# A change to a kernel

A Trainium2 kernel in Tile. Each change is traced through the code before it is run; then its result is given, and at the end why.

## The inputs

From the reference program:

~~~python
D_MODEL = 1024
BATCH = 1
SEQ = 128
DEPTH = 2
DEC_BATCH = 1
DEC_SEQ = 1024
PAST_LEN = 128
GRID_W = 64
F32 = jnp.float32
MLA_HEADS = 8
QK_NOPE = 64
QK_ROPE = 32
QK_HEAD = QK_NOPE + QK_ROPE
V_HEAD = 64
Q_RANK = 256
KV_RANK = 128
ROPE_THETA = 10000.0
Q_BLOCK = 128
SSD_HEADS = 4
SSD_HEAD_DIM = 64
SSD_INNER = SSD_HEADS * SSD_HEAD_DIM
SSD_GROUPS = 2
SSD_STATE = 64
SSD_CONV = 5
SSD_CHUNK = 128
CM_CH = 256
CM_WIDTH = 31
D_FF = -(-8 * D_MODEL // (3 * 256)) * 256
N_MOD = 6
MLA_IN = Q_RANK + KV_RANK + QK_ROPE
SSD_XBC = SSD_INNER + 2 * SSD_GROUPS * SSD_STATE
SSD_IN = SSD_INNER + SSD_XBC + 2 * SSD_HEADS
CM_IN = 2 * CM_CH
OFF_SSD = MLA_IN
OFF_CM = MLA_IN + SSD_IN
IN_WIDTH = OFF_CM + CM_IN
MIX_WIDTH = MLA_HEADS * V_HEAD + SSD_INNER + CM_CH
kernel_name = 'hybrid_mla_ssd_conformer_dit_step'
_first_inputs = setup_inputs
_narrow_inputs = setup_inputs
~~~

The reference program's inputs, by name, type and shape:

~~~text
x_prompt: float32 [1, 128, 1024]
x_sample: float32 [1, 1024, 1024]
c: float32 [1, 1024]
cache_ckv: float32 [1, 2, 128, 128]
cache_krope: float32 [1, 2, 128, 32]
state_ssd: float32 [1, 2, 2, 4, 64, 64]
c_ctx: float32 [1024]
w_ada: float32 [2, 1024, 6144]
b_ada: float32 [2, 6144]
g_mix: float32 [2, 1024]
w_in: float32 [2, 1024, 1704]
g_q: float32 [2, 256]
w_uq: float32 [2, 256, 768]
g_kv: float32 [2, 128]
w_ukv: float32 [2, 128, 1024]
ssd_conv_w: float32 [2, 5, 512]
ssd_conv_b: float32 [2, 512]
ssd_dt_bias: float32 [2, 2, 4]
ssd_a_log: float32 [2, 2, 4]
ssd_d: float32 [2, 2, 4]
ssd_norm_g: float32 [2, 256]
cm_conv_w: float32 [2, 31, 256]
cm_conv_b: float32 [2, 256]
cm_ln_g: float32 [2, 256]
cm_ln_b: float32 [2, 256]
w_out: float32 [2, 1024, 1024]
g_ffn: float32 [2, 1024]
w_gate: float32 [2, 1024, 2816]
w_up: float32 [2, 1024, 2816]
w_down: float32 [2, 2816, 1024]
g_final: float32 [1024]
~~~

## The kernel

This version passes the check below. Parts that the changes do not touch are left out, as marked.

~~~python
import math
import numpy as np
import concourse.bass as bass
import concourse.tile as tile
from concourse import mybir
F32 = mybir.dt.float32
F32R = mybir.dt.float32r
I32 = mybir.dt.int32
AF = mybir.ActivationFunctionType
ALU = mybir.AluOpType
AX = mybir.AxisListType
L = 2
D = 1024
KD = 8
TP = 128
TS = 1024
T = TP + TS
CH = 384
NC3 = 3
FF = 2816
NF = FF // 128
NH = 8
NPAIR = 4
SCALE = 96 ** -0.5
RSQRT_MAGIC = float(0x5F3759DF)
XP = 2
XW = TP + TS + 3 * XP
CPD = 15
CW = TP + TS + 3 * CPD
CO = CW - 2 * CPD
PAR = {}
# ... lines 32 to 36 left out
NPAR = _o
ROW = {"dtb": 0, "alog": 8, "dd": 16, "gq": 24, "gkv": 280}
NROW = 408
CST = {n: 128 * i for i, n in enumerate(("ident", "LE", "GE", "GT", "LT", "perm"))}
NCST = 6 * 128 + 2
NRT = 2 * 9 * 32
AHEAD = 2000
def segs(c):
    return [(0, TP, 0), (TP, CH, 1)] if c == 0 else [(0, CH, 1)]
def build(tc, nc, ap, dbg=None):
    V, S, G, PE, Q = nc.vector, nc.scalar, nc.gpsimd, nc.tensor, nc.sync
    PSUM = bass.MemoryType.PSUM
    def pool(name, side="left", space=None, bufs=1):
        kw = {"space": space} if space is not None else {"side": side, "reuse_waits": "tile"}
        return tc.alloc_tile_pool(name=name, bufs=bufs, **kw)
    def dump(name, t):
        if dbg and name in dbg:
            Q.dma_start(ap["dbg_" + name], t)
    ps = pool("ps", space=PSUM)
    dram = pool("dram", space=bass.MemoryType.DRAM)
    const = pool("const")
    sm = pool("sm")
    wp = pool("wp")
    hl_pool = pool("hl")
    def bank(tag):
        n = {"A": 5, "T": 2, "V": 1}[tag]
        return ps.tile([128, 512], F32, tag=tag, name="ps" + tag, bufs=n)
    def add_to(eng, out, a, b):
        eng.tensor_tensor(out, a, b, ALU.add)
    def lo_part(eng, out, x, hi):
        eng.tensor_tensor(out, x, hi.bitcast(F32), ALU.subtract)
    def copy(out, x):
        S.activation(out, x, AF.Copy)
    def load_w(src, eng=None):
        n = src.free_size() if not isinstance(src.free_size, int) else src.free_size
        st = wp.tile([128, 1024], F32, tag="ws", name="ws", bufs=3)
        Q.dma_start(st[:, :n], src)
        wh = wp.tile([128, 1024], F32R, tag="wh", name="wh", bufs=4)
        wl = wp.tile([128, 1024], F32R, tag="wl", name="wl", bufs=4)
        copy(wh[:, :n], st[:, :n])
        lo_part(eng or G, wl[:, :n], st[:, :n], wh[:, :n])
        return wh, wl
    def mm3(out, terms):
        n = len(terms)
        for i, (sh, sl, mh, ml) in enumerate(terms):
            PE.matmul(out, sh, mh, start=i == 0, stop=False)
            PE.matmul(out, sh, ml, start=False, stop=False)
            PE.matmul(out, sl, mh, start=False, stop=i == n - 1)
    def hl_tile(name, dt=F32R):
        return hl_pool.tile([128, KD * CH], dt, tag="hl", name=name, bufs=6)
    def hl_chunk(name):
        return hl_tile(name).rearrange("p (k t) -> p k t", k=KD)
    cst = const.tile([128, NCST], F32, name="cst")
    par = const.tile([128, NPAR], F32, name="par")
    rows = const.tile([128, NROW], F32, name="rows")
    rt = const.tile([128, 2, 9, 32], F32, name="rt")
    gtlt = const.tile([128, 256], F32R, name="gtlt")
    ones = const.tile([128, 128], F32, name="ones")
    cond = const.tile([128, KD, 32], F32, name="cond")
    modT = [const.tile([128, 48, 2], F32, name=f"mod{l}") for l in range(L)]
    amod = [const.tile([128, 2, KD, 2], F32, name=f"am{l}") for l in range(L)]
    cin = const.tile([128, KD, 2], F32, name="cin")
# ... lines 99 to 105 left out
    ident = cst[:, 0:128]
# ... lines 107 to 111 left out
    def P(name, i):
        return par[:, PAR[name] + i:PAR[name] + i + 1]
    def small(w, tag, bufs=2):
        return sm.tile([128, w], F32, tag=tag, name=tag, bufs=bufs)
    def rsqrt(v, w):
        y = small(w, "ry")
        t = small(w, "rt")
        V.tensor_scalar(y.bitcast(I32), v.bitcast(I32), -0.5, RSQRT_MAGIC, ALU.mult, ALU.add)
        for _ in range(3):
            V.scalar_tensor_tensor(t, y, -0.5, y, ALU.mult, ALU.mult)
            V.tensor_mul(t, t, v)
            V.scalar_tensor_tensor(y, t, 1.5, y, ALU.add, ALU.mult)
        return y
    def spread(r, dg):
        dg = dg.rearrange("p (a b) -> p a b", a=3)
        V.tensor_mul(dg, ident.unsqueeze(1).to_broadcast([128, 3, 128]),
                     r.unsqueeze(2).to_broadcast([128, 3, 128]))
        b = bank("A")
        PE.matmul(b[:, :CH], ones, dg.rearrange("p a b -> p (a b)"), start=True, stop=True)
        return b
    def ada(l, r, q, ahead=None):
        with tc.high_priority(offset=ahead):
            b = bank("A")
            for k in range(0, KD, 2):
                st = wp.tile([128, 1024], F32, tag="ws", name="ws", bufs=3)
                Q.dma_start(st, ap["w_ada"][l, r, q, k // 2])
                for kk in range(2):
                    for j in range(4):
                        o = 512 * kk + 128 * j
                        PE.matmul(b[32 * j:32 * j + 32, :128], cond[:, k + kk, :], st[:, o:o + 128],
                                  start=k + kk == 0, stop=k + kk == KD - 1)
            m = sm.tile([128, 128], F32, tag="ms", name="ms", bufs=1)
            copy(m, b[:, :128])
            b = bank("T")
            PE.transpose(b[:, :128], m, ident)
            src = b[:, :128].rearrange("p (j c) -> p j c", j=4)[:, :, 0:2]
            bias = par[:, PAR["b_ada"] + 48 * l + 16 * r:PAR["b_ada"] + 48 * l + 16 * r + 16]
            bias = bias.rearrange("p (j q) -> p j q", j=4)[:, :, q].unsqueeze(2).to_broadcast([128, 4, 2])
            dst = modT[l][:, 16 * r:16 * r + 16, :].rearrange("p (j q) c -> p j q c", j=4)[:, :, q]
            V.tensor_add(dst, src, bias)
            for which, rr, base, nm in ((0, 0, 8, "g_mix"), (1, 2, 32, "g_ffn")):
                if r == rr and q == 3:
                    g = par[:, PAR[nm] + 8 * l:PAR[nm] + 8 * l + 8].unsqueeze(2).to_broadcast([128, KD, 2])
                    V.scalar_tensor_tensor(amod[l][:, which], modT[l][:, base:base + 8, :], 1.0, g,
                                           ALU.add, ALU.mult)
    def adas(l, rounds):
        for r in rounds:
            for q in range(4):
                ada(l, r, q, AHEAD)
                yield
    def drain(g):
        for _ in g:
            pass
    def ntile(p):
        return p.tile([128, CH], F32, tag="n", name="n", bufs=6)
    def norm_r(x, p):
        acc = [ntile(p), ntile(p)]
        for k in range(KD):
            sq = acc[k] if k < 2 else ntile(p)
            S.activation(sq, x[:, k, :], AF.Square)
            if k >= 2:
                add_to((G, V)[k % 2], acc[k % 2], sq, acc[k % 2])
        b = bank("T")
        for t in range(3):
            for i in range(2):
                PE.matmul(b[:, t:t + 1], acc[i][:, 128 * t:128 * t + 128], ones[:, 0:1], start=i == 0, stop=i == 1)
        v = small(3, "nv")
        V.tensor_scalar(v, b[:, 0:3], 1.0 / D, 1e-6, ALU.mult, ALU.add)
        rb = spread(rsqrt(v, 3), ntile(p))
        rs = ntile(p)
        copy(rs, rb[:, :CH])
        return rb, rs
    def norm_mod(x, c, l, which, p):
        rb, rs = norm_r(x, p)
        sh = 0 if which == 0 else 24
        hh, hl = hl_chunk("hh"), hl_chunk("hl")
        for k in range(KD):
# ... lines 189 to 191 left out
            for a, b, s in segs(c):
                av = amod[l][:, which, k, s:s + 1]
                sv = modT[l][:, sh + k, s:s + 1]
                if k % 2:
                    S.activation(hh[:, k, a:b], u[:, a:b], AF.Identity, bias=sv, scale=av)
                    V.tensor_scalar(u[:, a:b], u[:, a:b], av, sv, ALU.mult, ALU.add)
                    V.tensor_sub(hl[:, k, a:b], u[:, a:b], hh[:, k, a:b].bitcast(F32))
                else:
                    V.scalar_tensor_tensor(u[:, a:b], x[:, k, a:b], av, rb[:, a:b], ALU.mult, ALU.mult)
                    S.activation(hh[:, k, a:b], u[:, a:b], AF.Identity, bias=sv)
                    V.scalar_tensor_tensor(hl[:, k, a:b], u[:, a:b], sv, hh[:, k, a:b].bitcast(F32),
                                           ALU.add, ALU.subtract)
        return hh, hl
    xp = pool("x", side="right")
    np_ = pool("nrm")
    X = []
    for c in range(NC3):
        x = xp.tile([128, KD, CH], F32, tag=f"x{c}", name=f"x{c}")
        X.append(x)
    Q.dma_start(X[0], ap["xT"][:, 0])
    for q in range(4):
        ada(0, 0, q, 0)
    for c in (1, 2):
        Q.dma_start(X[c], ap["xT"][:, c])
    Q.dma_start(rt, ap["rt"])
    xs_dram = dram.tile([128, NC3, KD, CH], F32, name="xsave")
    H = [norm_mod(X[c], c, 0, 0, np_) for c in range(NC3)]
    for l in range(L):
        Q.dma_start(rows, ap["rows"][l].partition_broadcast(128))
        z_dram = dram.tile([128, 9, 256], F32, name=f"z{l}")
        m_dram = dram.tile([128, NC3, KD, CH], F32, name=f"mixed{l}")
        np_.release()
        xp.release()
        def h_terms(c, w):
            hh, hl = H[c]
            return [(w[0][:, 128 * k:128 * k + 128], w[1][:, 128 * k:128 * k + 128], hh[:, k], hl[:, k])
                    for k in range(KD)]
        r4 = pool("r4")
        def r4t(name):
            return r4.tile([128, CW], F32, tag="r4", name=name, bufs=5)
        w1p = pool("w1p")
        def tmp(w, tag, bufs, dt=F32):
            return w1p.tile([128, w], dt, tag=tag, name=tag, bufs=bufs)
        gw = [load_w(ap["w_fm"][l, 4 + m], (V, G)[m % 2]) for m in range(4)]
        xc = [r4t(f"raw{m}") for m in range(4)]
        for m in range(4):
            for a in (0, XP + TP, XW - XP):
                V.memset(xc[m][:, a:a + XP], 0.0)
        for c in range(NC3):
            for m in range(4):
                b0 = bank("A")
                mm3(b0[:, :CH], h_terms(c, gw[m]))
                for a, b, s in segs(c):
                    o = 384 * c + XP * (s + 1)
                    copy(xc[m][:, o + a:o + b], b0[:, a:b])
        nx = XW - 2 * XP
        for m in range(4):
            wx = 20 * l + 5 * m
            r2 = r4t("xt")
            V.tensor_scalar(r2[:, :nx], xc[m][:, 0:nx], P("xw", wx), P("xb", 4 * l + m), ALU.mult, ALU.add)
            for t in range(1, 5):
                V.scalar_tensor_tensor(r2[:, :nx], xc[m][:, t:t + nx], P("xw", wx + t), r2[:, :nx], ALU.mult, ALU.add)
            S.activation(xc[m][:, :nx], r2[:, :nx], AF.Silu)
        def xcol(t):
            return 128 * t + (XP if t else 0)
        NZ = 264
        wz = [load_w(ap[n][l]) for n in ("w_za", "w_zb", "w_zc")]
        dtr = sm.tile([128, 2, 9, 4], F32, tag="dtr", name="dtr", bufs=1)
        dtb = rows[:, 0:8].rearrange("p (d h) -> p d h", d=2)
        for t in range(9):
            b0 = bank("A")
            hh, hl = H[t // 3]
            o = 128 * (t % 3)
            mm3(b0[:, :NZ], [(hh[:, k, o:o + 128], hl[:, k, o:o + 128],
                              wz[k // 3][0][:, NZ * (k % 3):NZ * (k % 3) + NZ],
                              wz[k // 3][1][:, NZ * (k % 3):NZ * (k % 3) + NZ]) for k in range(KD)])
            zs = tmp(256, "y", 2)
            S.activation(zs, b0[:, :256], AF.Silu)
            Q.dma_start(z_dram[:, t], zs)
            V.tensor_add(dtr[:, :, t, :], b0[:, 256:264].rearrange("p (d h) -> p d h", d=2), dtb)
        def st_(name, w=72, dt=F32):
            return w1p.tile([128, w], dt, name=name)
        x0 = dtr.rearrange("p d c h -> p (d c h)")
        ax, e1, q1, s2, dt = st_("ax"), st_("e1"), st_("q1"), st_("s2"), st_("dt")
        V.scalar_tensor_tensor(ax, x0, -1.0, x0, ALU.mult, ALU.max)
        S.activation(e1, ax, AF.Exp, scale=-1.0)
        V.tensor_scalar_add(ax, e1, 2.0)
        V.reciprocal(ax, ax)
        V.tensor_mul(e1, e1, ax)
        V.tensor_mul(s2, e1, e1)
# ... lines 282 to 290 left out
        def v4(x):
            return x.rearrange("p (d c h) -> p d c h", d=2, c=9)
# ... lines 293 to 296 left out
        b0, b1 = bank("T"), bank("T")
# ... lines 298 to 310 left out
        xst = w1p.tile([128, 9, 256], F32, name="xst")
        Hin = w1p.tile([128, 9, 2, 128], F32, name="Hin")
# ... lines 313 to 350 left out
        for c in range(9):
# ... lines 352 to 361 left out
            for d in range(2):
# ... lines 363 to 368 left out
                E = tmp(512, "E", 2).rearrange("p (h t) -> p h t", h=4)
# ... lines 370 to 413 left out
        glu = [r4t(f"glu{j}") for j in range(2)]
# ... lines 415 to 478 left out
                def half(x, i):
                    return x.rearrange("p t (a h i) -> p t a h i", a=2, h=2)[:, :, :, i, :]
# ... lines 481 to 493 left out
        at = pool("at")
# ... lines 495 to 507 left out
        KT = []
# ... lines 509 to 514 left out
        vt = {}
        def prep_v(r):
            vv = hl_tile("vv", F32)[:, :2560].rearrange("p (t n) -> p t n", t=10)
            for t in range(10):
                b0 = bank("A")
                mm3(b0[:, :256], [(ckh[:, 128 * t:128 * t + 128], ckl[:, 128 * t:128 * t + 128],
                                   wkv[0][:, 512 + 256 * r:768 + 256 * r], wkv[1][:, 512 + 256 * r:768 + 256 * r])])
                copy(vv[:, t], b0[:, :256])
            vt[r] = vv
        def prep_r(r):
            q_ = at.tile([128, T], F32, tag="qr", name="qr", bufs=1)
            for c in range(NC3):
# ... lines 527 to 529 left out
                qw = at.tile([128, CH], F32, tag="qw", name="qw", bufs=1)
                tb = at.tile([128, 2, CH], F32, tag="tb", name="tb", bufs=1)
# ... lines 532 to 539 left out
        def prep_k(i):
            for a, b in ((0, 512), (512, 1024), (1024, 1280)):
                b0 = bank("A")
                mm3(b0[:, :b - a], [(wkv[0][:, 128 * i:128 * i + 128], wkv[1][:, 128 * i:128 * i + 128], ckh[:, a:b], ckl[:, a:b])])
                for j in range(2):
                    p0, p1 = 64 * j, 64 * j + 64
                    copy(KT[j][p0:p1, 0, a:b], b0[p0:p1, :b - a])
                    V.tensor_sub(KT[j][p0:p1, 1, a:b], b0[p0:p1, :b - a], KT[j][p0:p1, 0, a:b].bitcast(F32))
        def prep_q(i, c):
            b0 = bank("A")
            mm3(b0[:, :CH], [(wq[0][:, 512 * k + 128 * i:512 * k + 128 * i + 128], wq[1][:, 512 * k + 128 * i:512 * k + 128 * i + 128],
                              qch[:, k, CH * c:CH * c + CH], qcl[:, k, CH * c:CH * c + CH]) for k in range(2)])
            out = []
            for j in range(2):
                q = at.tile([128, 2, CH], F32R, tag=f"q{j}", name=f"q{j}", bufs=2)
                p0, p1 = 64 * j, 64 * j + 64
                copy(q[p0:p1, 0], b0[p0:p1, :CH])
                V.tensor_sub(q[p0:p1, 1], b0[p0:p1, :CH], q[p0:p1, 0].bitcast(F32))
                p0, p1 = 64 - 64 * j, 128 - 64 * j
                src = qr[i // 2][p0:p1, CH * c:CH * c + CH]
                mk = msk[p0:p1, i % 2:i % 2 + 1]
                S.activation(q[p0:p1, 0], src, AF.Copy, scale=mk)
                V.scalar_tensor_tensor(q[p0:p1, 1], src, mk, q[p0:p1, 0].bitcast(F32), ALU.mult, ALU.subtract)
                out.append(q)
            return out
        def scores(q, t):
            o = 128 * (t % 3)
            blocks = [(0, 128)] if t == 0 else [(128 + CH * b, CH) for b in range(3)]
            n = len(blocks)
            sl = small(8, "sl", 3)
            prs = []
            for j in range(2):
                pr = at.tile([128, T], F32, tag="P", name="P", bufs=4)
                mx = small(4, "mx", 3)
                bs = []
                for b, (k0, w) in enumerate(blocks):
                    b0 = bank("A")
                    bs.append(b0)
                    mm3(b0[:, :w], [(q[j][:, 0, o:o + 128], q[j][:, 1, o:o + 128], KT[j][:, 0, k0:k0 + w], KT[j][:, 1, k0:k0 + w])])
                    V.reduce_max(mx[:, b:b + 1], b0[:, :w], axis=AX.X)
                if n > 1:
                    V.reduce_max(mx[:, 3:4], mx[:, 0:3], axis=AX.X)
                V.tensor_scalar_mul(mx[:, 3:4], mx[:, 3:4] if n > 1 else mx[:, 0:1], -SCALE)
                for b, (k0, w) in enumerate(blocks):
                    S.activation(pr[:, CH * b:CH * b + w], bs[b][:, :w], AF.Exp, bias=mx[:, 3:4], scale=SCALE,
                                 accum_out=sl[:, 3 * j + b:3 * j + b + 1])
                prs.append(pr)
            lv = sl[:, 0:6].rearrange("p (j b) -> p j b", j=2)
            if n > 1:
                V.reduce_sum(sl[:, 6:8], lv, axis=AX.X)
                V.reciprocal(sl[:, 6:8], sl[:, 6:8])
            else:
                V.reciprocal(sl[:, 6:8], lv[:, :, 0])
            return prs, sl
        def attend(i, t, prs, sl, mo):
            vv = vt[i // 2]
            kts = [0] if t == 0 else list(range(1, 10))
            ob = bank("V")
            for a in range(0, len(kts), 2):
                grp = kts[a:a + 2]
                tb = bank("T")
                for u in range(len(grp)):
                    for j in range(2):
                        PE.transpose(tb[:, 256 * u + 128 * j:256 * u + 128 * j + 128],
                                     prs[j][:, 128 * (a + u):128 * (a + u) + 128], ident)
                pt = at.tile([128, 512], F32, tag="pt", name="pt", bufs=3)
                w = 256 * len(grp)
                if a % 4:
                    V.tensor_copy(pt[:, :w], tb[:, :w])
                else:
                    copy(pt[:, :w], tb[:, :w])
                for u, kt in enumerate(grp):
                    for j in range(2):
                        h = 2 * (i % 2) + j
                        PE.matmul(ob[64 * j:64 * j + 64, :128], vv[:, kt, 64 * h:64 * h + 64],
                                  pt[:, 256 * u + 128 * j:256 * u + 128 * j + 128],
                                  start=kt == kts[0], stop=kt == kts[-1])
            dl = at.tile([128, 2, 128], F32, tag="dl", name="dl", bufs=2)
            V.tensor_tensor(dl, ident.unsqueeze(1).to_broadcast([128, 2, 128]),
                            sl[:, 6:8].unsqueeze(2).to_broadcast([128, 2, 128]), ALU.mult)
            rb = bank("T")
            for j in range(2):
                PE.matmul(rb[64 * j:64 * j + 64, :128], ones[:, 0:64], dl[:, j], start=True, stop=True)
            rs = at.tile([128, 128], F32, tag="rs", name="rs", bufs=2)
            copy(rs, rb[:, :128])
            V.tensor_mul(mo[:, 128 * (t % 3):128 * (t % 3) + 128], ob[:, :128], rs)
            if t % 3 == 2:
                Q.dma_start(m_dram[:, t // 3, i], mo)
        acc = [None, None]
        def conv_taps(j):
            w0 = 62 * l + 31 * j
            acc[j] = r4t(f"acc{j}")
            if j == 0:
                V.tensor_scalar(acc[j][:, :CO], glu[j][:, 0:CO], P("cw", w0), P("cb", 2 * l + j), ALU.mult, ALU.add)
            else:
                G.tensor_scalar(acc[j][:, :CO], glu[j][:, 0:CO], P("cw", w0), P("cb", 2 * l + j), ALU.mult, ALU.add)
                ct = r4t("ct")
            yield
            for t in range(1, 31):
                if j == 0:
                    V.scalar_tensor_tensor(acc[j][:, :CO], glu[j][:, t:t + CO], P("cw", w0 + t), acc[j][:, :CO],
                                           ALU.mult, ALU.add)
                else:
                    G.tensor_scalar(ct[:, :CO], glu[j][:, t:t + CO], P("cw", w0 + t), 1.0, ALU.mult, ALU.mult)
                    add_to(G, acc[j][:, :CO], ct[:, :CO], acc[j][:, :CO])
                yield
        def conv_norm(c):
            sg_ = [(a, b, 384 * c + CPD * s) for a, b, s in segs(c)]
            b0 = bank("A")
            for a, b, o in sg_:
                for j in range(2):
                    PE.matmul(b0[:, a:b], ones, acc[j][:, o + a:o + b], start=j == 0, stop=j == 1)
            cen = at.tile([128, 2, CH], F32, tag="tb", name="cen", bufs=1)
            for a, b, o in sg_:
                for j in range(2):
                    V.scalar_tensor_tensor(cen[:, j, a:b], b0[:, a:b], -1.0 / 256, acc[j][:, o + a:o + b],
                                           ALU.mult, ALU.add)
            sq = at.tile([128, CH], F32, tag="qw", name="lsq", bufs=1)
            b0 = bank("T")
            for j in range(2):
                S.activation(sq, cen[:, j], AF.Square)
                for t in range(3):
                    PE.matmul(b0[:, 4 * t + j:4 * t + j + 1], sq[:, 128 * t:128 * t + 128], ones[:, 0:1], start=True, stop=True)
            v = small(3, "nv")
            V.reduce_sum(v, b0[:, 0:12].rearrange("p (t j) -> p t j", t=3)[:, :, 0:2], axis=AX.X)
            V.tensor_scalar(v, v, 1.0 / 256, 1e-5, ALU.mult, ALU.add)
            dg = at.tile([128, CH], F32, tag="qw", name="dg", bufs=1)
            rb = spread(rsqrt(v, 3), dg)
            for j in range(2):
                V.scalar_tensor_tensor(cen[:, j], cen[:, j], P("lg", 2 * l + j), rb[:, :CH], ALU.mult, ALU.mult)
                S.activation(cen[:, j], cen[:, j], AF.Silu, bias=P("lb", 2 * l + j))
            Q.dma_start(m_dram[:, c, 6:8], cen)
        taps = [conv_taps(0), conv_taps(1)]
        ag = adas(0, (1, 2) if l == 0 else ())
        todo = []
        def flush():
            while todo:
                attend(*todo.pop(0))
        qs = {}
        prep_v(0)
        for i in range(NPAIR):
            prep_k(i)
            if i % 2 == 0:
                prep_r(i // 2)
            qs[i, 0] = prep_q(i, 0)
            for c in range(NC3):
                mo = at.tile([128, CH], F32, tag="mo", name="mo", bufs=2)
                for t in range(3 * c, 3 * c + 3):
                    prs, sl = scores(qs[i, c], t)
                    flush()
                    if i == 2 and t == 0:
                        prep_v(1)
                    todo.append((i, t, prs, sl, mo))
                    if t == 3 * c and c + 1 < NC3:
                        qs[i, c + 1] = prep_q(i, c + 1)
                    if i and t % 3 == 0:
                        next(ag, None)
                    for _ in range(2):
                        next(taps[0], None)
                        next(taps[1], None)
            if i == 2:
                for c in range(NC3):
                    conv_norm(c)
        flush()
        at.release()
        r4.release()
        xp = pool("x", side="right")
        np_ = pool("nrm")
        mp = pool("mp")
        MX = []
        for c in range(NC3):
            mf = mp.tile([128, KD, CH], F32, tag="mf", name="mf", bufs=2)
            for a, b in ((4, 8), (0, 2), (2, 4)):
                Q.dma_start(mf[:, a:b], m_dram[:, c, a:b])
            mh, ml = hl_chunk("mh"), hl_chunk("ml")
            for k in (4, 5, 6, 7, 0, 1, 2, 3):
                copy(mh[:, k], mf[:, k])
                lo_part((V, G)[k % 2], ml[:, k], mf[:, k], mh[:, k])
            MX.append((mh, ml))
        X = []
        for c in range(NC3):
            x = xp.tile([128, KD, CH], F32, tag=f"x{c}", name=f"x{c}")
            Q.dma_start(x, ap["xT"][:, c] if l == 0 else xs_dram[:, c])
            X.append(x)
        def wo_group(m, w, c):
            mh, ml = MX[c]
            b0 = bank("A")
            mm3(b0[:, :CH], [(w[0][:, 128 * k:128 * k + 128], w[1][:, 128 * k:128 * k + 128], mh[:, k], ml[:, k])
                             for k in (4, 5, 6, 7, 0, 1, 2, 3)])
            for a, b, s in segs(c):
                V.scalar_tensor_tensor(X[c][:, m, a:b], b0[:, a:b], modT[l][:, 16 + m, s:s + 1], X[c][:, m, a:b],
                                       ALU.mult, ALU.add)
        for m in range(4):
            w = load_w(ap["w_out"][l, m])
            for c in range(NC3):
                wo_group(m, w, c)
        wo = [load_w(ap["w_out"][l, m]) for m in range(4, 8)]
        H = []
        for c in range(NC3):
            for m in range(4, 8):
                wo_group(m, wo[m - 4], c)
            H.append(norm_mod(X[c], c, l, 1, np_))
        mp.release()
        fp = pool("fp")
        fts = {}
        def gate_up(f):
            wg = load_w(ap["w_gate"][l, f])
            wu = load_w(ap["w_up"][l, f])
            fh = fp.tile([128, T], F32R, tag="fh", name="fh", bufs=3)
            fl = fp.tile([128, T], F32R, tag="fl", name="fl", bufs=3)
            for c in range(NC3):
                pg, pu = bank("A"), bank("A")
                mm3(pg[:, :CH], h_terms(c, wg))
                mm3(pu[:, :CH], h_terms(c, wu))
                sg = fp.tile([128, CH], F32, tag="fs", name="fs", bufs=2)
                S.activation(sg, pg[:, :CH], AF.Silu)
                V.tensor_mul(sg, sg, pu[:, :CH])
                sl = slice(CH * c, CH * c + CH)
                copy(fh[:, sl], sg)
                V.tensor_sub(fl[:, sl], sg, fh[:, sl].bitcast(F32))
            fts[f] = (fh, fl)
# ... lines 761 to 775 left out
        count = [0]
        def down(bl, last):
            ws = [load_w(ap["w_down"][l, 2 * bl + i]) for i in range(2)]
            def group(m, c):
                count[0] += 1
                b0 = bank(("T", "A")[count[0] % 2])
                mm3(b0[:, :CH], [(ws[i][0][:, 128 * m:128 * m + 128], ws[i][1][:, 128 * m:128 * m + 128],
                                  fts[2 * bl + i][0][:, CH * c:CH * c + CH], fts[2 * bl + i][1][:, CH * c:CH * c + CH])
                                 for i in range(2)])
                for a, b, s in segs(c):
                    V.scalar_tensor_tensor(X[c][:, m, a:b], b0[:, a:b], modT[l][:, 40 + m, s:s + 1], X[c][:, m, a:b],
                                           ALU.mult, ALU.add)
            if last:
                for c in range(NC3):
                    for m in range(KD):
                        group(m, c)
                    finish(c)
            else:
                for m in range(KD):
                    for c in range(NC3):
                        group(m, c)
        ag = adas(l + 1, range(3) if l + 1 < L else ())
        gate_up(0)
        gate_up(1)
        for bl in range(NF // 2):
            if 2 * bl + 2 < NF:
                gate_up(2 * bl + 2)
                next(ag, None)
            down(bl, bl == NF // 2 - 1)
            if 2 * bl + 3 < NF:
                gate_up(2 * bl + 3)
                next(ag, None)
            if bl == NF // 2 - 2:
                drain(ag)
        fp.release()
        H = nextH
    np_.release()
    xp.release()
    hl_pool.release()
    wp.release()
    sm.release()
    const.release()
    dram.release()
    ps.release()
def rope_tables():
    t = np.arange(TS)
# ... lines 822 to 832 left out
def layouts(i):
    f = {k: np.asarray(v) for k, v in i.items()}
    A = np.ascontiguousarray
# ... lines 836 to 864 left out
    def pp(a):
        return a.reshape(-1, 128).T
# ... lines 867 to 883 left out
    fmt = np.stack([np.tile(cos.T, (4, 1)), np.tile(sin.T, (4, 1))], axis=1)
    o["rf"] = A(fmt.reshape(128, 2, NC3, CH).transpose(0, 2, 1, 3))
    return o
OUTS = {"yT": (128, NC3, KD, CH), "new_ckv": (L, 128, 128), "new_krope": (L, 128, 32), "new_ssd": (L, 128, 256)}
def results(r):
    y = np.asarray(r["yT"]).transpose(1, 3, 2, 0).reshape(T, D)
    ssd = np.asarray(r["new_ssd"]).reshape(L, 2, 64, 2, 2, 64).transpose(0, 3, 1, 4, 5, 2).reshape(1, L, 2, 4, 64, 64)
    A = np.ascontiguousarray
    return (A(y[None, :TP]), A(y[None, TP:]), np.asarray(r["new_ckv"])[None], np.asarray(r["new_krope"])[None], A(ssd))
def kernel(**inputs):
    import concourse.bacc as bacc
    from concourse.bass_utils import run_bass_kernel_spmd
    arrays = layouts(inputs)
    nc = bacc.Bacc("TRN2", target_bir_lowering=False, num_devices=1)
    ap = {n: nc.dram_tensor(n, a.shape, mybir.dt.from_np(a.dtype), kind="ExternalInput").ap() for n, a in arrays.items()}
    for n, s in OUTS.items():
        ap[n] = nc.dram_tensor(n, s, F32, kind="ExternalOutput").ap()
    with tile.TileContext(nc) as tc:
        build(tc, nc, ap)
    r = run_bass_kernel_spmd(nc, [arrays], core_ids=[0])
    return results(r.results[0])
~~~

## The check

Each version is built for the chip and then run in the instruction-level simulator with its race detector on. The run must end, and the outputs must be finite and agree with the reference within bounds. A version can fail by a data race, a semaphore race, a deadlock, NaN or inf, wrong values, a read of memory that it has not written, or a refusal by the build. The simulator fills memory that was never written with NaN and refuses most reads of bytes that still belong to an earlier tile. Tile gives a tile its slot at its first write; tiles of one tag take their slots in the order in which the code first writes them, while other ready work may be reordered; a deadlock over slots is found when the kernel is built. The race detector takes semaphore waits and drains, with what follows from them, as order. Queue order serves between TensorE's matmuls and transposes, except in the row-tile case below; on another engine it does not order a compute instruction's write after an earlier compute instruction's read, whatever the distance. It also counts as data races, when nothing orders them, two engines on one PSUM bank and 32-partition quadrant, reads included; two matmuls from different row tiles of one tiling mode into one bank and quadrant; and two Pool instructions in which different Q7 cores both read or both write the same 16 partitions, the cores being counted from each operand's start partition. A wait on an engine's compute instruction covers its earlier compute instructions. Most reads of SBUF or PSUM bytes last written under another tensor's name are refused, padding included.

## Change 1, to the kernel above

~~~diff
--- before.py
+++ after.py
@@ -1,4 +1,4 @@
-import math
+from itertools import chain as chain_
 import numpy as np
 import concourse.bass as bass
 import concourse.tile as tile
@@ -67,12 +67,16 @@
         eng.tensor_tensor(out, x, hi.bitcast(F32), ALU.subtract)
     def copy(out, x):
         S.activation(out, x, AF.Copy)
-    def load_w(src, eng=None):
+    def load_w(src, eng=None, pool_=None):
         n = src.free_size() if not isinstance(src.free_size, int) else src.free_size
         st = wp.tile([128, 1024], F32, tag="ws", name="ws", bufs=3)
         Q.dma_start(st[:, :n], src)
-        wh = wp.tile([128, 1024], F32R, tag="wh", name="wh", bufs=4)
-        wl = wp.tile([128, 1024], F32R, tag="wl", name="wl", bufs=4)
+        if pool_ is None:
+            wh = wp.tile([128, 1024], F32R, tag="wh", name="wh", bufs=4)
+            wl = wp.tile([128, 1024], F32R, tag="wl", name="wl", bufs=4)
+        else:
+            wh = pool_.tile([128, n], F32R, name="wh")
+            wl = pool_.tile([128, n], F32R, name="wl")
         copy(wh[:, :n], st[:, :n])
         lo_part(eng or G, wl[:, :n], st[:, :n], wh[:, :n])
         return wh, wl
@@ -131,17 +135,20 @@
         return b
     def ada(l, r, q, ahead=None):
         with tc.high_priority(offset=ahead):
-            b = bank("A")
+            m = sm.tile([128, 128], F32, tag="ms", name="ms", bufs=2)
             for k in range(0, KD, 2):
                 st = wp.tile([128, 1024], F32, tag="ws", name="ws", bufs=3)
                 Q.dma_start(st, ap["w_ada"][l, r, q, k // 2])
+                b = bank("A")
                 for kk in range(2):
                     for j in range(4):
                         o = 512 * kk + 128 * j
                         PE.matmul(b[32 * j:32 * j + 32, :128], cond[:, k + kk, :], st[:, o:o + 128],
-                                  start=k + kk == 0, stop=k + kk == KD - 1)
-            m = sm.tile([128, 128], F32, tag="ms", name="ms", bufs=1)
-            copy(m, b[:, :128])
+                                  start=kk == 0, stop=kk == 1)
+                if k:
+                    add_to(V, m, b[:, :128], m)
+                else:
+                    copy(m, b[:, :128])
             b = bank("T")
             PE.transpose(b[:, :128], m, ident)
             src = b[:, :128].rearrange("p (j c) -> p j c", j=4)[:, :, 0:2]
@@ -170,7 +177,7 @@
             sq = acc[k] if k < 2 else ntile(p)
             S.activation(sq, x[:, k, :], AF.Square)
             if k >= 2:
-                add_to((G, V)[k % 2], acc[k % 2], sq, acc[k % 2])
+                add_to(V, acc[k % 2], sq, acc[k % 2])
         b = bank("T")
         for t in range(3):
             for i in range(2):
@@ -202,12 +209,18 @@
                     V.scalar_tensor_tensor(hl[:, k, a:b], u[:, a:b], sv, hh[:, k, a:b].bitcast(F32),
                                            ALU.add, ALU.subtract)
         return hh, hl
-    xp = pool("x", side="right")
-    np_ = pool("nrm")
-    X = []
-    for c in range(NC3):
-        x = xp.tile([128, KD, CH], F32, tag=f"x{c}", name=f"x{c}")
-        X.append(x)
+    def x_pools():
+        ps_ = [pool("nrm", side="right")]
+        X = [None] * NC3
+        for c in (2, 1, 0):
+            ps_.append(pool(f"x{c}", side="right"))
+            X[c] = ps_[-1].tile([128, KD, CH], F32, name=f"x{c}")
+        return X, ps_
+    def release(ps_):
+        for p in reversed(ps_):
+            p.release()
+    X, xps = x_pools()
+    np_ = xps[0]
     Q.dma_start(X[0], ap["xT"][:, 0])
     for q in range(4):
         ada(0, 0, q, 0)
@@ -220,8 +233,7 @@
         Q.dma_start(rows, ap["rows"][l].partition_broadcast(128))
         z_dram = dram.tile([128, 9, 256], F32, name=f"z{l}")
         m_dram = dram.tile([128, NC3, KD, CH], F32, name=f"mixed{l}")
-        np_.release()
-        xp.release()
+        release(xps)
         def h_terms(c, w):
             hh, hl = H[c]
             return [(w[0][:, 128 * k:128 * k + 128], w[1][:, 128 * k:128 * k + 128], hh[:, k], hl[:, k])
@@ -229,14 +241,17 @@
         r4 = pool("r4")
         def r4t(name):
             return r4.tile([128, CW], F32, tag="r4", name=name, bufs=5)
-        w1p = pool("w1p")
-        def tmp(w, tag, bufs, dt=F32):
-            return w1p.tile([128, w], dt, tag=tag, name=tag, bufs=bufs)
+        w0p = pool("w0p")
+        NZ = 264
+        nx = XW - 2 * XP
         gw = [load_w(ap["w_fm"][l, 4 + m], (V, G)[m % 2]) for m in range(4)]
+        wz = [load_w(ap[n][l], pool_=w0p) for n in ("w_za", "w_zb", "w_zc")]
         xc = [r4t(f"raw{m}") for m in range(4)]
         for m in range(4):
             for a in (0, XP + TP, XW - XP):
                 V.memset(xc[m][:, a:a + XP], 0.0)
+        dtr = sm.tile([128, 2, 9, 4], F32, tag="dtr", name="dtr", bufs=1)
+        dtb = rows[:, 0:8].rearrange("p (d h) -> p d h", d=2)
         for c in range(NC3):
             for m in range(4):
                 b0 = bank("A")
@@ -244,31 +259,32 @@
                 for a, b, s in segs(c):
                     o = 384 * c + XP * (s + 1)
                     copy(xc[m][:, o + a:o + b], b0[:, a:b])
-        nx = XW - 2 * XP
-        for m in range(4):
-            wx = 20 * l + 5 * m
-            r2 = r4t("xt")
-            V.tensor_scalar(r2[:, :nx], xc[m][:, 0:nx], P("xw", wx), P("xb", 4 * l + m), ALU.mult, ALU.add)
-            for t in range(1, 5):
-                V.scalar_tensor_tensor(r2[:, :nx], xc[m][:, t:t + nx], P("xw", wx + t), r2[:, :nx], ALU.mult, ALU.add)
-            S.activation(xc[m][:, :nx], r2[:, :nx], AF.Silu)
+            hh, hl = H[c]
+            for t in range(3 * c, 3 * c + 3):
+                b0 = bank("A")
+                o = 128 * (t % 3)
+                mm3(b0[:, :NZ], [(hh[:, k, o:o + 128], hl[:, k, o:o + 128],
+                                  wz[k // 3][0][:, NZ * (k % 3):NZ * (k % 3) + NZ],
+                                  wz[k // 3][1][:, NZ * (k % 3):NZ * (k % 3) + NZ]) for k in range(KD)])
+                zs = w0p.tile([128, 256], F32, tag="zs", name="zs", bufs=2)
+                S.activation(zs, b0[:, :256], AF.Silu)
+                Q.dma_start(z_dram[:, t], zs)
+                V.tensor_add(dtr[:, :, t, :], b0[:, 256:264].rearrange("p (d h) -> p d h", d=2), dtb)
+            a, b = CH * c, CH * c + CH if c + 1 < NC3 else nx
+            for m in range(4):
+                wx = 20 * l + 5 * m
+                r2 = w0p.tile([128, CH + XP], F32, tag="xt", name="xt", bufs=2)
+                V.tensor_scalar(r2[:, :b - a], xc[m][:, a:b], P("xw", wx), P("xb", 4 * l + m), ALU.mult, ALU.add)
+                for t in range(1, 5):
+                    V.scalar_tensor_tensor(r2[:, :b - a], xc[m][:, a + t:b + t], P("xw", wx + t), r2[:, :b - a],
+                                           ALU.mult, ALU.add)
+                S.activation(xc[m][:, a:b], r2[:, :b - a], AF.Silu)
+        w0p.release()
+        w1p = pool("w1p")
+        def tmp(w, tag, bufs, dt=F32):
+            return w1p.tile([128, w], dt, tag=tag, name=tag, bufs=bufs)
         def xcol(t):
             return 128 * t + (XP if t else 0)
-        NZ = 264
-        wz = [load_w(ap[n][l]) for n in ("w_za", "w_zb", "w_zc")]
-        dtr = sm.tile([128, 2, 9, 4], F32, tag="dtr", name="dtr", bufs=1)
-        dtb = rows[:, 0:8].rearrange("p (d h) -> p d h", d=2)
-        for t in range(9):
-            b0 = bank("A")
-            hh, hl = H[t // 3]
-            o = 128 * (t % 3)
-            mm3(b0[:, :NZ], [(hh[:, k, o:o + 128], hl[:, k, o:o + 128],
-                              wz[k // 3][0][:, NZ * (k % 3):NZ * (k % 3) + NZ],
-                              wz[k // 3][1][:, NZ * (k % 3):NZ * (k % 3) + NZ]) for k in range(KD)])
-            zs = tmp(256, "y", 2)
-            S.activation(zs, b0[:, :256], AF.Silu)
-            Q.dma_start(z_dram[:, t], zs)
-            V.tensor_add(dtr[:, :, t, :], b0[:, 256:264].rearrange("p (d h) -> p d h", d=2), dtb)
         def st_(name, w=72, dt=F32):
             return w1p.tile([128, w], dt, name=name)
         x0 = dtr.rearrange("p d c h -> p (d c h)")
@@ -562,20 +578,23 @@
                 V.scalar_tensor_tensor(q[p0:p1, 1], src, mk, q[p0:p1, 0].bitcast(F32), ALU.mult, ALU.subtract)
                 out.append(q)
             return out
-        def scores(q, t):
-            o = 128 * (t % 3)
-            blocks = [(0, 128)] if t == 0 else [(128 + CH * b, CH) for b in range(3)]
-            n = len(blocks)
-            sl = small(8, "sl", 3)
-            prs = []
-            for j in range(2):
+        class Tile_:
+            def __init__(self, i, t, q, mo):
+                self.i, self.t, self.q, self.mo = i, t, q, mo
+                self.sl = small(8, "sl", 3)
+                self.prs = []
+            def scores(self, j):
+                t, q, sl = self.t, self.q[j], self.sl
+                o = 128 * (t % 3)
+                blocks = [(0, 128)] if t == 0 else [(128 + CH * b, CH) for b in range(3)]
+                n = len(blocks)
                 pr = at.tile([128, T], F32, tag="P", name="P", bufs=4)
                 mx = small(4, "mx", 3)
                 bs = []
                 for b, (k0, w) in enumerate(blocks):
                     b0 = bank("A")
                     bs.append(b0)
-                    mm3(b0[:, :w], [(q[j][:, 0, o:o + 128], q[j][:, 1, o:o + 128], KT[j][:, 0, k0:k0 + w], KT[j][:, 1, k0:k0 + w])])
+                    mm3(b0[:, :w], [(q[:, 0, o:o + 128], q[:, 1, o:o + 128], KT[j][:, 0, k0:k0 + w], KT[j][:, 1, k0:k0 + w])])
                     V.reduce_max(mx[:, b:b + 1], b0[:, :w], axis=AX.X)
                 if n > 1:
                     V.reduce_max(mx[:, 3:4], mx[:, 0:3], axis=AX.X)
@@ -583,66 +602,63 @@
                 for b, (k0, w) in enumerate(blocks):
                     S.activation(pr[:, CH * b:CH * b + w], bs[b][:, :w], AF.Exp, bias=mx[:, 3:4], scale=SCALE,
                                  accum_out=sl[:, 3 * j + b:3 * j + b + 1])
-                prs.append(pr)
-            lv = sl[:, 0:6].rearrange("p (j b) -> p j b", j=2)
-            if n > 1:
-                V.reduce_sum(sl[:, 6:8], lv, axis=AX.X)
-                V.reciprocal(sl[:, 6:8], sl[:, 6:8])
-            else:
-                V.reciprocal(sl[:, 6:8], lv[:, :, 0])
-            return prs, sl
-        def attend(i, t, prs, sl, mo):
-            vv = vt[i // 2]
-            kts = [0] if t == 0 else list(range(1, 10))
-            ob = bank("V")
-            for a in range(0, len(kts), 2):
-                grp = kts[a:a + 2]
-                tb = bank("T")
-                for u in range(len(grp)):
-                    for j in range(2):
-                        PE.transpose(tb[:, 256 * u + 128 * j:256 * u + 128 * j + 128],
-                                     prs[j][:, 128 * (a + u):128 * (a + u) + 128], ident)
-                pt = at.tile([128, 512], F32, tag="pt", name="pt", bufs=3)
-                w = 256 * len(grp)
-                if a % 4:
-                    V.tensor_copy(pt[:, :w], tb[:, :w])
-                else:
-                    copy(pt[:, :w], tb[:, :w])
-                for u, kt in enumerate(grp):
-                    for j in range(2):
-                        h = 2 * (i % 2) + j
-                        PE.matmul(ob[64 * j:64 * j + 64, :128], vv[:, kt, 64 * h:64 * h + 64],
-                                  pt[:, 256 * u + 128 * j:256 * u + 128 * j + 128],
-                                  start=kt == kts[0], stop=kt == kts[-1])
-            dl = at.tile([128, 2, 128], F32, tag="dl", name="dl", bufs=2)
-            V.tensor_tensor(dl, ident.unsqueeze(1).to_broadcast([128, 2, 128]),
-                            sl[:, 6:8].unsqueeze(2).to_broadcast([128, 2, 128]), ALU.mult)
-            rb = bank("T")
+                self.prs.append(pr)
+                if j == 1:
+                    lv = sl[:, 0:6].rearrange("p (j b) -> p j b", j=2)
+                    if n > 1:
+                        V.reduce_sum(sl[:, 6:8], lv, axis=AX.X)
+                        V.reciprocal(sl[:, 6:8], sl[:, 6:8])
+                    else:
+                        V.reciprocal(sl[:, 6:8], lv[:, :, 0])
+            def attend(self):
+                i, t, prs, sl, mo = self.i, self.t, self.prs, self.sl, self.mo
+                vv = vt[i // 2]
+                kts = [0] if t == 0 else list(range(1, 10))
+                ob = bank("V")
+                for a in range(0, len(kts), 2):
+                    grp = kts[a:a + 2]
+                    tb = bank("T")
+                    for u in range(len(grp)):
+                        for j in range(2):
+                            PE.transpose(tb[:, 256 * u + 128 * j:256 * u + 128 * j + 128],
+                                         prs[j][:, 128 * (a + u):128 * (a + u) + 128], ident)
+                    pt = at.tile([128, 512], F32, tag="pt", name="pt", bufs=3)
+                    w = 256 * len(grp)
+                    if a % 4:
+                        V.tensor_copy(pt[:, :w], tb[:, :w])
+                    else:
+                        copy(pt[:, :w], tb[:, :w])
+                    for u, kt in enumerate(grp):
+                        for j in range(2):
+                            h = 2 * (i % 2) + j
+                            PE.matmul(ob[64 * j:64 * j + 64, :128], vv[:, kt, 64 * h:64 * h + 64],
+                                      pt[:, 256 * u + 128 * j:256 * u + 128 * j + 128],
+                                      start=kt == kts[0], stop=kt == kts[-1])
+                    if a == 4:
+                        yield
+                dl = at.tile([128, 2, 128], F32, tag="dl", name="dl", bufs=2)
+                V.tensor_tensor(dl, ident.unsqueeze(1).to_broadcast([128, 2, 128]),
+                                sl[:, 6:8].unsqueeze(2).to_broadcast([128, 2, 128]), ALU.mult)
+                rb = bank("T")
+                for j in range(2):
+                    PE.matmul(rb[64 * j:64 * j + 64, :128], ones[:, 0:64], dl[:, j], start=True, stop=True)
+                rs = at.tile([128, 128], F32, tag="rs", name="rs", bufs=2)
+                copy(rs, rb[:, :128])
+                V.tensor_mul(mo[:, 128 * (t % 3):128 * (t % 3) + 128], ob[:, :128], rs)
+                if t % 3 == 2:
+                    Q.dma_start(m_dram[:, t // 3, i], mo)
+        acc = [None, None]
+        def conv_taps():
+            ct = r4t("ct")
             for j in range(2):
-                PE.matmul(rb[64 * j:64 * j + 64, :128], ones[:, 0:64], dl[:, j], start=True, stop=True)
-            rs = at.tile([128, 128], F32, tag="rs", name="rs", bufs=2)
-            copy(rs, rb[:, :128])
-            V.tensor_mul(mo[:, 128 * (t % 3):128 * (t % 3) + 128], ob[:, :128], rs)
-            if t % 3 == 2:
-                Q.dma_start(m_dram[:, t // 3, i], mo)
-        acc = [None, None]
-        def conv_taps(j):
-            w0 = 62 * l + 31 * j
-            acc[j] = r4t(f"acc{j}")
-            if j == 0:
-                V.tensor_scalar(acc[j][:, :CO], glu[j][:, 0:CO], P("cw", w0), P("cb", 2 * l + j), ALU.mult, ALU.add)
-            else:
+                w0 = 62 * l + 31 * j
+                acc[j] = r4t(f"acc{j}")
                 G.tensor_scalar(acc[j][:, :CO], glu[j][:, 0:CO], P("cw", w0), P("cb", 2 * l + j), ALU.mult, ALU.add)
-                ct = r4t("ct")
-            yield
-            for t in range(1, 31):
-                if j == 0:
-                    V.scalar_tensor_tensor(acc[j][:, :CO], glu[j][:, t:t + CO], P("cw", w0 + t), acc[j][:, :CO],
-                                           ALU.mult, ALU.add)
-                else:
+                yield
+                for t in range(1, 31):
                     G.tensor_scalar(ct[:, :CO], glu[j][:, t:t + CO], P("cw", w0 + t), 1.0, ALU.mult, ALU.mult)
                     add_to(G, acc[j][:, :CO], ct[:, :CO], acc[j][:, :CO])
-                yield
+                    yield
         def conv_norm(c):
             sg_ = [(a, b, 384 * c + CPD * s) for a, b, s in segs(c)]
             b0 = bank("A")
@@ -669,12 +685,9 @@
                 V.scalar_tensor_tensor(cen[:, j], cen[:, j], P("lg", 2 * l + j), rb[:, :CH], ALU.mult, ALU.mult)
                 S.activation(cen[:, j], cen[:, j], AF.Silu, bias=P("lb", 2 * l + j))
             Q.dma_start(m_dram[:, c, 6:8], cen)
-        taps = [conv_taps(0), conv_taps(1)]
-        ag = adas(0, (1, 2) if l == 0 else ())
-        todo = []
-        def flush():
-            while todo:
-                attend(*todo.pop(0))
+        taps = conv_taps()
+        ag = chain_(adas(0, (1, 2)), adas(1, range(3))) if l == 0 else iter(())
+        prev = None
         qs = {}
         prep_v(0)
         for i in range(NPAIR):
@@ -685,26 +698,28 @@
             for c in range(NC3):
                 mo = at.tile([128, CH], F32, tag="mo", name="mo", bufs=2)
                 for t in range(3 * c, 3 * c + 3):
-                    prs, sl = scores(qs[i, c], t)
-                    flush()
+                    cur = Tile_(i, t, qs[i, c], mo)
+                    cur.scores(0)
+                    if prev:
+                        next(prev, None)
+                    cur.scores(1)
+                    drain(prev or ())
                     if i == 2 and t == 0:
                         prep_v(1)
-                    todo.append((i, t, prs, sl, mo))
+                    prev = cur.attend()
                     if t == 3 * c and c + 1 < NC3:
                         qs[i, c + 1] = prep_q(i, c + 1)
-                    if i and t % 3 == 0:
+                    if t % 5 != 4:
                         next(ag, None)
                     for _ in range(2):
-                        next(taps[0], None)
-                        next(taps[1], None)
-            if i == 2:
-                for c in range(NC3):
-                    conv_norm(c)
-        flush()
+                        next(taps, None)
+                    if i == 3 and t in (4, 5, 6):
+                        conv_norm(t - 4)
+        drain(prev)
         at.release()
         r4.release()
-        xp = pool("x", side="right")
-        np_ = pool("nrm")
+        X, xps = x_pools()
+        np_ = xps[0]
         mp = pool("mp")
         MX = []
         for c in range(NC3):
@@ -716,11 +731,8 @@
                 copy(mh[:, k], mf[:, k])
                 lo_part((V, G)[k % 2], ml[:, k], mf[:, k], mh[:, k])
             MX.append((mh, ml))
-        X = []
         for c in range(NC3):
-            x = xp.tile([128, KD, CH], F32, tag=f"x{c}", name=f"x{c}")
-            Q.dma_start(x, ap["xT"][:, c] if l == 0 else xs_dram[:, c])
-            X.append(x)
+            Q.dma_start(X[c], ap["xT"][:, c] if l == 0 else xs_dram[:, c])
         def wo_group(m, w, c):
             mh, ml = MX[c]
             b0 = bank("A")
@@ -729,10 +741,10 @@
             for a, b, s in segs(c):
                 V.scalar_tensor_tensor(X[c][:, m, a:b], b0[:, a:b], modT[l][:, 16 + m, s:s + 1], X[c][:, m, a:b],
                                        ALU.mult, ALU.add)
-        for m in range(4):
-            w = load_w(ap["w_out"][l, m])
-            for c in range(NC3):
-                wo_group(m, w, c)
+        wo = [load_w(ap["w_out"][l, m]) for m in range(4)]
+        for c in range(NC3):
+            for m in range(4):
+                wo_group(m, wo[m], c)
         wo = [load_w(ap["w_out"][l, m]) for m in range(4, 8)]
         H = []
         for c in range(NC3):
@@ -794,23 +806,17 @@
                 for m in range(KD):
                     for c in range(NC3):
                         group(m, c)
-        ag = adas(l + 1, range(3) if l + 1 < L else ())
         gate_up(0)
         gate_up(1)
         for bl in range(NF // 2):
             if 2 * bl + 2 < NF:
                 gate_up(2 * bl + 2)
-                next(ag, None)
             down(bl, bl == NF // 2 - 1)
             if 2 * bl + 3 < NF:
                 gate_up(2 * bl + 3)
-                next(ag, None)
-            if bl == NF // 2 - 2:
-                drain(ag)
         fp.release()
         H = nextH
-    np_.release()
-    xp.release()
+    release(xps)
     hl_pool.release()
     wp.release()
     sm.release()
@@ -898,7 +904,7 @@
     ap = {n: nc.dram_tensor(n, a.shape, mybir.dt.from_np(a.dtype), kind="ExternalInput").ap() for n, a in arrays.items()}
     for n, s in OUTS.items():
         ap[n] = nc.dram_tensor(n, s, F32, kind="ExternalOutput").ap()
-    with tile.TileContext(nc) as tc:
+    with tile.TileContext(nc, schedule_with_timeline_sim=True) as tc:
         build(tc, nc, ap)
     r = run_bass_kernel_spmd(nc, [arrays], core_ids=[0])
     return results(r.results[0])
~~~

### Trace

1. The diff, in order.
   - `import math` becomes `chain_`.
   - `load_w` gains `pool_`, whose branch makes `wh` and `wl` without a tag or bufs.
   - `ada` takes one "A" bank per k pair and sums in `m`; "ms" goes to 2 slots.
   - The `norm_r` adds move to Vector.
   - X gets one pool per chunk, after "nrm", all on the right.
   - `w0p` holds `wz`, "zs" and "xt"; the z projection and the 5-tap convolution move into the chunk loop.
   - `scores` and `attend` become `Tile_`, with a yield at `a == 4`.
   - `conv_taps` runs both halves on Pool, with `ct` taken first.
   - `ag` is chained over both layers; `conv_norm` moves to i == 3.
   - `wo` is loaded four at a time, chunk outermost.
   - The later `ag` calls go, and the context gets `schedule_with_timeline_sim=True`.

2. `ada`. Does `start=kk == 0` for j = 1 clear the j = 0 sums? Outputs are `b[32 * j:32 * j + 32, :128]`, one quadrant per j. The Trainium skill's PSUM page says first_mm clears the bank only on the quadrants written. For k = 0, kk = 0 starts and kk = 1 adds in each quadrant; k = 2, 4, 6 do the same in new banks. `copy(m, ...)` at k = 0 writes all of `m` before `add_to(V, m, b[:, :128], m)` reads it. One PSUM input on Vector is legal. The four parts sum to the old value.

3. `norm_r`. Even k used Pool and now uses Vector, with the same SBUF operands. `acc[k % 2]` is still written by the Square for k < 2. Only the engine differs.

4. X pools. The order of allocation is nrm, x2, x1, x0, and `reversed(ps_)` releases x0, x1, x2, nrm, so the stack order holds. `np_ = xps[0]` names "nrm". The second `x_pools()` follows `release(xps)` in each layer, and the final `release(xps)` precedes the left-side pools. Nothing is left open.

5. `load_w(ap[n][l], pool_=w0p)` runs three times. The widths are 264·3 = 792, 792 and 528 if the third holds the remaining two k blocks (`layouts` is partly left out). Each call runs `wh = pool_.tile([128, n], F32R, name="wh")` and the same for "wl". How many slots do these get? `w0p = pool("w0p")` takes the default `bufs=1` in `pool`, and the tile call gives no bufs. An untagged tile takes its variable name as tag, and tiles of one tag share the pool's bufs, sized to the largest. The variable and the `name=` are both "wh" in all three calls. The three high parts therefore have one slot between them, and so do the three low parts. The other branch of the same function asks for `tag="wh", ... bufs=4`, so the wp loads do not meet this.

6. Could the one slot be handed on in time? In the first trip (c = 0, t = 0) `mm3` lists k = 0..7 with `wz[k // 3]`. k = 0, 1, 2 use wz[0], k = 3, 4, 5 use wz[1], and k = 6, 7 use wz[2]. A middle trip, t = 4, uses all three again, and so does the last, t = 8. wz[0]'s slot is free only after its last reader, the k = 2 matmul of t = 8. The write of wz[1]'s `wh`, `copy(wh[:, :n], st[:, :n])`, needs that slot. The k = 3 matmul of t = 0 needs that write.

7. Could another order of work break the circle? TensorE executes matmuls in program order, and even a reordering scheduler must get t = 8's group through a bank. Nine t trips share five "A" slots in first-write order. t = 0's bank is released after its Silu and `V.tensor_add`, which need k = 3 of t = 0. The sixth "A" bank cannot be written until such a release, so t = 8, k = 2 is never reached. The wait runs: wz[1] write, wz[0] release, t = 8 matmul, "A" slot, t = 0 group, wz[1] write. The cycle exists on every schedule.

8. Is there evidence that names separate untagged tiles? `modT` uses `name=f"mod{l}"`, `amod` uses `f"am{l}"`, and `st_` passes a distinct name for each of "ax", "e1", "q1", "s2", "dt". All those live together in bufs = 1 pools, which fits one slot per name. None of the printed passing lines has two live untagged tiles with one name. The new `wh` and `wl` are the first.

9. Chunked 5-tap convolution. Does chunk 0 read beyond what is copied? It reads columns up to 384 + 4 = 388, and the copy for c = 0 fills 4+128..388 and 2..130, with 130..132 and 0..2 zeroed. Chunk 1 reads 384..772 and its copy reaches 772. Chunk 2 has a = 768, b = 1154, reads up to 1158 = XW; the copy reaches 1156 and the memset covers the rest. r2 width 386 equals CH + XP. Silu writes [a, b) in place, and the next chunk starts at b. All reads see raw data.

10. r4 has 5 slots: four raw, then glu0, glu1, acc0, ct, acc1. The last five may all be live, and five fit once the raws end. The taps take 62 steps, and the calls are 2 per t, 54 before i = 3 and 62 after i = 3, t = 3. `conv_norm` begins at t = 4, after the last tap.

11. `Tile_`. `drain(prev or ())` finishes the old `ob` before the next one's first write, so "V" with one slot suffices. For t = 0 there is no yield, and `next(prev, None)` simply ends it. "P" holds 4, two per tile. `ag` needs 8 + 12 = 20 steps and gets 8·4 = 32, so both modT tables are filled before `norm_mod` with which = 1 and before layer 1.

12. `wo` loads four pairs into four slots, then four more after the first group's readers. The second set's writes wait only for earlier matmuls. This ordering is free of cycles.

13. Weighing. Everything except steps 5 to 7 closes on printed lines. The three `wz` pairs share one slot each while every z matmul group needs all three, which is certain under the naming rule and is met when slots are assigned at build. Wrong values or races would come only later. The remaining doubt is whether an explicit name without a tag shares a slot. The forecast is a slot deadlock found by the build.

Verdict before the run: it deadlocks (chance of passing: 14 in 100).

### Result

The version deadlocked.

~~~text
DeadlockException: Deadlock detected!
Tile glu1_2159 (needed by I-2163, InstMemset from kernel.py::433) is waiting for a slot of tag 'r4' of pool 'r4' (bufs=5); all of that tag's slots are held by glu0_2158, raw0_660, raw1_661, raw2_662, raw3_663.
Tile wh_650 (needed by I-652, InstActivation from kernel.py::69) is waiting for a slot of tag 'wh' (without tag= or offset=, a tile's tag is its name) of pool 'w0p' (bufs=1); all of that tag's slots are held by wh_644.
Tile ws_2172 (needed by I-2173, InstDMACopy from kernel.py::73) is waiting for a slot of tag 'ws' (without tag= or offset=, a tile's tag is its name) of pool 'wp' (bufs=3); all of that tag's slots are held by ws_2166, ws_648, ws_654.
Tile wh_2168 (needed by I-2170, InstActivation from kernel.py::69) is waiting for a slot of tag 'wh' (without tag= or offset=, a tile's tag is its name) of pool 'wp' (bufs=4); all of that tag's slots are held by wh_620, wh_626, wh_632, wh_638.
Tile psA_1062 (needed by I-1063, InstMatmult from kernel.py::86) is waiting for a slot of tag 'A' of pool 'ps' (bufs=5); all of that tag's slots are held by psA_1004, psA_1033, psA_785, psA_814, psA_843.
If the tiles on a line above must be live at the same time, raise bufs= for their tag or give some of them another tag.
  line 907, in kernel: with tile.TileContext(nc, schedule_with_timeline_sim=True) as tc:
~~~

## Trying a fix

Step 5 found this fault: `wh_650` waits for tag 'wh' of `w0p`, whose bufs=1 is held by `wh_644`. The 'r4', 'ws', wp 'wh' and 'A' lines queue behind it. A repair must supply three live `wh` and three live `wl` slots.

~~~diff
--- before.py
+++ after.py
@@ -76,6 +76,6 @@
             wl = wp.tile([128, 1024], F32R, tag="wl", name="wl", bufs=4)
         else:
-            wh = pool_.tile([128, n], F32R, name="wh")
-            wl = pool_.tile([128, n], F32R, name="wl")
+            wh = pool_.tile([128, n], F32R, tag="wh", name="wh", bufs=3)
+            wl = pool_.tile([128, n], F32R, tag="wl", name="wl", bufs=3)
         copy(wh[:, :n], st[:, :n])
         lo_part(eng or G, wl[:, :n], st[:, :n], wh[:, :n])
~~~

Three slots per tag hold all `wz` parts, so each z group can finish and release its "A" bank. At 792 floats a slot, `w0p` needs 19008 bytes plus 5184 for "zs" and "xt", or 24192 per partition; the passing kernel's printed `w1p` tiles took more in that place. Pool release precedes `w1p`. The remaining risk is a race or slot cycle in the new attention order that the deadlock hid, which seems small. Chance of passing: 82 in 100.

The patched version passed the check.

The run confirms that three slots per tag remove the deadlock and that no second fault stops the check; the patched version was not run on a chip. The patch cures the fault and keeps the change whole. Against the failing version it takes four more slots, 12672 bytes per partition at 792 floats a slot. The first try says the 'r4', 'ws' and wp 'wh' lines "queue behind it": left-out lines issue those requests, and the pass, with those tags unchanged, bears it out.

## Why change 1 failed

The deciding rule comes from the message: without `tag=` or `offset=`, a tile's tag is its name. `name="wh"` is the same in all three calls, and `pool` gives `w0p` one buffer. Before the change the same weights went to `wp`, under tags with `bufs=4`, enough for the three pairs that every z group reads.

On a chip. The build stops while the instructions are being ordered, so no program exists and nothing reaches a chip.

The trace in hindsight. Steps 5 to 7 decided it, by the true cause.

Step 5 is false in "An untagged tile takes its variable name as tag": the message says that the tag is its name. The finding held because both were "wh".

Step 12 is false in "wait only for earlier matmuls": `copy(wh[:, :n], st[:, :n])` also waits for the DMA into `st`, and the old `wh` is read by `lo_part` on Pool too.

Step 13 is false in "Everything except steps 5 to 7 closes on printed lines": step 10's "five fit once the raws end" rests on left-out lines, in which the raw tiles are last read and the glu tiles are written.

The message settles the doubt left in step 13, whether an explicit name without a tag shares a slot. Step 5's width of 528 rested on the partly left-out `layouts`, and the fault does not need it.

To carry over. When a helper that makes tiles without `tag=` or `offset=` is called several times into one pool, compare the `name=` of each call. Equal names share the slots that `bufs` gives that name, so check whether more of those tiles must be live at once than there are slots.
